# Seven-product scheme for the first group of the mixer's output projection, with borrowed buffers and a merged T tile

A Trainium2 kernel in Tile, reviewed for correctness before it was run.

## The reference

~~~python
import math
import jax, jax.numpy as jnp
from jax import lax
import numpy as np
D_MODEL = 2048
BATCH = 1
SEQ = 256
DEPTH = 1
D_MIX = D_MODEL
D_LRU = D_MIX // 2
D_SC = D_MIX - D_LRU
N_LRU_HEADS = 8
LRU_HEAD_DIM = D_LRU // N_LRU_HEADS
N_SC_HEADS = 8
LRU_CONV_WIDTH = 4
SC_CONV_WIDTH = 3
LRU_C = 8.0
D_FF = 5632
FFN_RESIDUAL_SCALE = 0.5
NORM_EPS = 1e-6
D_IN_PROJ = 2 * D_LRU + 3 * D_SC
kernel_name = "hawk_shortconv_macaron_hybrid"
def rms_norm(x, gain):
    xf = x.astype(jnp.float32)
    var = jnp.mean(xf * xf, axis=-1, keepdims=True)
    return (xf * lax.rsqrt(var + NORM_EPS) * gain.astype(jnp.float32)).astype(x.dtype)
def swiglu_ffn(x, w_gate, w_up, w_down):
    return (jax.nn.silu(x @ w_gate) * (x @ w_up)) @ w_down
def causal_depthwise_conv(x, w):
    K = w.shape[0]
    S = x.shape[1]
    xp = jnp.pad(x, ((0, 0), (K - 1, 0), (0, 0)))
    y = xp[:, 0:S] * w[0]
    for k in range(1, K):
        y = y + xp[:, k:k + S] * w[k]
    return y
def _lru_combine(left, right):
    a_l, b_l = left
    a_r, b_r = right
    return a_l * a_r, a_r * b_l + b_r
def rg_lru(x, w_a, b_a, w_i, b_i, lam):
    Bsz, S, W = x.shape
    xh = x.reshape(Bsz, S, N_LRU_HEADS, LRU_HEAD_DIM)
    r = jax.nn.sigmoid(jnp.einsum('bshi,hij->bshj', xh, w_a) + b_a).reshape(Bsz, S, W)
    i = jax.nn.sigmoid(jnp.einsum('bshi,hij->bshj', xh, w_i) + b_i).reshape(Bsz, S, W)
    log_a = -LRU_C * r.astype(jnp.float32) * jax.nn.softplus(-lam.astype(jnp.float32))
    a = jnp.exp(log_a)
    mult = jnp.sqrt(-jnp.expm1(2.0 * log_a))
    u = mult * (i * x).astype(jnp.float32)
    _, h = lax.associative_scan(_lru_combine, (a, u), axis=1)
    return h.astype(x.dtype)
def setup_inputs(seed: int = 0) -> dict:
    key = jax.random.key(seed)
    ks = jax.random.split(key, 32)
    f32 = jnp.float32
    def normal(k, shape, fan_in):
        return jax.random.normal(k, shape, f32) * (fan_in ** -0.5)
    def gain(k, shape):
        return 1.0 + 0.02 * jax.random.normal(k, shape, f32)
    def small(k, shape):
        return 0.01 * jax.random.normal(k, shape, f32)
    L = DEPTH
    a0 = jax.random.uniform(ks[13], (L, D_LRU), f32, 0.9, 0.999) ** (1.0 / LRU_C)
    lru_lambda = jnp.log(a0) - jnp.log1p(-a0)
    return {
        "x": jax.random.normal(ks[0], (BATCH, SEQ, D_MODEL), f32),
        "ffn1_norm": gain(ks[1], (L, D_MODEL)),
        "ffn1_w_gate": normal(ks[2], (L, D_MODEL, D_FF), D_MODEL),
        "ffn1_w_up": normal(ks[3], (L, D_MODEL, D_FF), D_MODEL),
        "ffn1_w_down": normal(ks[4], (L, D_FF, D_MODEL), D_FF),
        "mix_norm": gain(ks[5], (L, D_MODEL)),
        "w_in": normal(ks[6], (L, D_MODEL, D_IN_PROJ), D_MODEL),
        "lru_conv_w": normal(ks[7], (L, LRU_CONV_WIDTH, D_LRU), LRU_CONV_WIDTH),
        "lru_conv_b": small(ks[8], (L, D_LRU)),
        "lru_w_a": normal(ks[9], (L, N_LRU_HEADS, LRU_HEAD_DIM, LRU_HEAD_DIM), LRU_HEAD_DIM),
        "lru_b_a": small(ks[10], (L, N_LRU_HEADS, LRU_HEAD_DIM)),
        "lru_w_i": normal(ks[11], (L, N_LRU_HEADS, LRU_HEAD_DIM, LRU_HEAD_DIM), LRU_HEAD_DIM),
        "lru_b_i": small(ks[12], (L, N_LRU_HEADS, LRU_HEAD_DIM)),
        "lru_lambda": lru_lambda,
        "sc_conv_w": normal(ks[14], (L, SC_CONV_WIDTH, D_SC), SC_CONV_WIDTH),
        "lru_out_norm": gain(ks[15], (L, D_LRU)),
        "sc_out_norm": gain(ks[16], (L, D_SC)),
        "w_out": normal(ks[17], (L, D_MIX, D_MODEL), D_MIX),
        "ffn2_norm": gain(ks[18], (L, D_MODEL)),
        "ffn2_w_gate": normal(ks[19], (L, D_MODEL, D_FF), D_MODEL),
        "ffn2_w_up": normal(ks[20], (L, D_MODEL, D_FF), D_MODEL),
        "ffn2_w_down": normal(ks[21], (L, D_FF, D_MODEL), D_FF),
        "final_norm": gain(ks[22], (D_MODEL,)),
    }
def reference(x, ffn1_norm, ffn1_w_gate, ffn1_w_up, ffn1_w_down, mix_norm, w_in,
              lru_conv_w, lru_conv_b, lru_w_a, lru_b_a, lru_w_i, lru_b_i, lru_lambda,
              sc_conv_w, lru_out_norm, sc_out_norm, w_out,
              ffn2_norm, ffn2_w_gate, ffn2_w_up, ffn2_w_down, final_norm):
    for l in range(DEPTH):
        x = x + FFN_RESIDUAL_SCALE * swiglu_ffn(rms_norm(x, ffn1_norm[l]),
                                                ffn1_w_gate[l], ffn1_w_up[l], ffn1_w_down[l])
        z = rms_norm(x, mix_norm[l]) @ w_in[l]
        o = 0
        lru_x = z[..., o:o + D_LRU]; o += D_LRU
        lru_gate = z[..., o:o + D_LRU]; o += D_LRU
        sc_b = z[..., o:o + D_SC]; o += D_SC
        sc_c = z[..., o:o + D_SC]; o += D_SC
        sc_x = z[..., o:o + D_SC]
        xc = causal_depthwise_conv(lru_x, lru_conv_w[l]) + lru_conv_b[l]
        h = rg_lru(xc, lru_w_a[l], lru_b_a[l], lru_w_i[l], lru_b_i[l], lru_lambda[l])
        y_lru = h * jax.nn.gelu(lru_gate, approximate=True)
        y_sc = sc_b * causal_depthwise_conv(sc_c * sc_x, sc_conv_w[l])
        y = jnp.concatenate([rms_norm(y_lru, lru_out_norm[l]),
                             rms_norm(y_sc, sc_out_norm[l])], axis=-1)
        x = x + y @ w_out[l]
        x = x + FFN_RESIDUAL_SCALE * swiglu_ffn(rms_norm(x, ffn2_norm[l]),
                                                ffn2_w_gate[l], ffn2_w_up[l], ffn2_w_down[l])
    return rms_norm(x, final_norm)
_drawn_inputs = setup_inputs
def setup_inputs(seed=0):
    import zlib
    import numpy as np
    out = dict(_drawn_inputs(seed))
    spreads = {}
    factors = {'ffn1_norm': 4.861,
     'lru_b_a': 49.762,
     'lru_b_i': 30.866,
     'lru_out_norm': 109.378,
     'sc_out_norm': 110.947,
     'ffn2_norm': 27.404,
     'final_norm': 22.639}
    for name, (base, spread) in spreads.items():
        noise = np.random.default_rng([zlib.crc32(name.encode()), seed]).standard_normal(out[name].shape)
        drawn = base * np.exp(spread * noise) if base else spread * noise
        out[name] = __import__('jax').numpy.asarray(drawn.astype(out[name].dtype))
    for name, factor in factors.items():
        out[name] = (out[name] * factor).astype(out[name].dtype)
    return out
~~~

## The kernel before

This version passed the check below.

Parts that the change does not touch are left out, as marked.

~~~python
import math
from collections import deque
from contextlib import ExitStack
import concourse.bass as bass
import concourse.tile as tile
from concourse import mybir
from concourse._compat import with_exitstack
from concourse.masks import make_identity
F32 = mybir.dt.float32
F32R = mybir.dt.float32r
U16 = mybir.dt.uint16
AF = mybir.ActivationFunctionType
ALU = mybir.AluOpType
AX = mybir.AxisListType
P = 128
D = 2048
S = 256
FF = 5632
NT = S // P
KD = D // P
KF = FF // P
CW = 512
NC_D = D // CW
UK = 4
NH = 8
EPS = 1e-6
SQRT_FLOOR = 2.0**-114
class Engine:
    pinned = False
    def __init__(self, tc, engine):
        self.tc, self.engine = tc, engine
    def __getattr__(self, name):
# ... lines 33 to 37 left out
def hybrid_block(ctx: ExitStack, tc: tile.TileContext, a: dict, out: bass.AP):
# ... lines 39 to 45 left out
    def defer(cost, fn):
        pending.append((cost, fn))
    def flush():
        while pending:
            pending.popleft()[1]()
    def pump(budget):
        owed[0] = min(owed[0], 0.0) + budget
        while pending and owed[0] > 0:
# ... lines 54 to 56 left out
    const = ctx.enter_context(tc.tile_pool(name="const", bufs=1))
    splits = ctx.enter_context(tc.tile_pool(name="splits", bufs=2))
    bigs = ctx.enter_context(tc.tile_pool(name="bigs", bufs=10))
    stream = ctx.enter_context(tc.tile_pool(name="stream", bufs=1, side="right"))
    raws = ctx.enter_context(tc.tile_pool(name="raws", bufs=3, side="right"))
    work = ctx.enter_context(tc.tile_pool(name="work", bufs=2, side="right"))
    psum = ctx.enter_context(tc.tile_pool(name="psum", bufs=8, space=bass.MemoryType.PSUM))
    def bank(name):
        return psum.tile([P, 512], F32, tag="ps", name=name)
    def f32(ap):
        return ap.bitcast(F32)
    xres = stream.tile([P, NT, D], F32, name="xres")
# ... lines 69 to 71 left out
    ident = const.tile([P, P], F32, name="ident")
    make_identity(nc, ident)
    ones = const.tile([P, P], F32, name="ones")
    dve.memset(ones, 1.0)
    vec = {}
    def load_vectors(group, name, engine):
        n = sum(g[2] for g in group)
        rows = const.tile([n, P], F32, name=f"rows_{name}")
        cols = const.tile([P, n], F32, name=f"cols_{name}")
        at = 0
        for key, ap, k in group:
            engine.dma_start(rows[at : at + k, :], ap.rearrange("(r p) -> r p", p=P))
            vec[key] = cols[:, at : at + k]
            at += k
        def turn():
            pv = bank(f"pv_{name}")
            pe.transpose(pv[:, :n], rows, ident[:n, :n])
# ... lines 89 to 92 left out
    root = const.tile([P, 1], F32, name="root")
# ... lines 94 to 119 left out
    def big(name):
        return bigs.tile([P, UK, 2 * S], F32R, tag="big", name=name)
    extra = []
    turn_of = {"split": 0}
    def load(src, name, pieces=((0, UK),), loaded=None, kept=False):
        if kept:
            raw = extra[1].tile([P, UK, CW], F32, tag="kept", name=f"raw_{name}", bufs=2)
        else:
            raw = raws.tile([P, UK, CW], F32, tag="raw", name=f"raw_{name}")
# ... lines 129 to 133 left out
    def splits_of(name):
# ... lines 135 to 139 left out
        hi = pool.tile([P, UK, CW], F32R, tag="hi", name=f"hi_{name}", bufs=bufs)
        lo = pool.tile([P, UK, CW], F32R, tag="lo", name=f"lo_{name}", bufs=bufs)
        return hi, lo, [(hi[:, j, :], lo[:, j, :]) for j in range(UK)]
    def parts_of(raw, name, pieces=((0, 2), (2, UK)), split=None):
        hi, lo, blk = splits_of(name)
        for i, e in pieces:
# ... lines 146 to 152 left out
        return blk
    def unit(src, name):
        return parts_of(load(src, name), name)
    def stationary(tile, t):
        return [(tile[:, j, t * P : (t + 1) * P], tile[:, j, S + t * P : S + (t + 1) * P]) for j in range(UK)]
    mixed, flat = "p (f b) -> p b f", "p (b f) -> p b f"
    pair = const.tile([P, NT, CW], F32, name="pair")
    tasks, moving, sides, seen, held = deque(), deque(), [0], set(), {}
    def part(src, turned):
# ... lines 162 to 165 left out
        return pair[:, sides[0]]
    def join(two, turned):
        tc.keep_in_program_order(act.copy(two.bitcast(U16).rearrange(mixed, b=2), turned.rearrange(flat, b=2)))
        return quad(two)
# ... lines 170 to 180 left out
    def on_the_way():
        return {task[0] for task in tasks} | {entry[1] for entry in moving}
    def multiply(targets, blk, apart=False, middle=None):
        more = dict(skip_group_check=True) if apart else {}
        for ps, st, begin, _ in targets:
# ... lines 186 to 195 left out
    class Norm:
        def __init__(self, name, gain):
            self.name, self.gain = name, gain
            self.xT = [None] * (KD // UK)
            self.ss = work.tile([P, NT, NC_D], F32, tag="ss", name=f"ss_{name}")
        def squares(self, c, engines=(act, act), spare=None):
            for t, engine in enumerate(engines):
# ... lines 203 to 205 left out
                else:
                    junk = work.tile([P, CW], F32, tag="junk", name=f"junk_{self.name}_{c}_{t}", bufs=1)
                    act.activation(junk, x, AF.Square, accum_out=part)
        def turn(self, ks):
            for k in ks:
                pt = bank(f"pt_{self.name}_{k}")[:, :S]
# ... lines 212 to 220 left out
        def cross(self, c, t, room):
            x = xres[:, t, c * CW : (c + 1) * CW]
            place = room(f"cross_{self.name}_{c}_{t}").bitcast(U16)
            def begin():
                return part(x, place)
            def store(two):
                v = join(two, place)
                if t == 0:
                    self.xT[c] = big(f"xT_{self.name}_{c}")
                for j in range(UK):
                    g = self.gain[:, UK * c + j : UK * c + j + 1]
                    hi, lo = (self.xT[c][:, j, o + t * P : o + (t + 1) * P] for o in (0, S))
                    act.activation(hi, v[:, j], AF.Copy, scale=g)
                    dve.scalar_tensor_tensor(lo, v[:, j], g, f32(hi), op0=ALU.mult, op1=ALU.subtract)
            tasks.append(((self.name, c), begin, store))
        def later(self, c, room, last=True):
            if c < NC_D - 1:
                for t in range(NT):
                    self.cross(c, t, room)
            elif last:
                defer(1.6, lambda: self.turn(range(4 * c, 4 * c + 4)))
            defer(0.1, lambda: self.squares(c))
        def factor(self):
            tot = work.tile([P, NT], F32, tag="tot", name=f"tot_{self.name}")
            dve.reduce_sum(tot, self.ss, axis=AX.X)
            self.r = inv_sqrt(tot, D, self.name)
        def rows(self, room):
            pb, dg = bank(f"pb_{self.name}"), room(f"diag_{self.name}")
            for t in range(NT):
                o = slice(t * P, (t + 1) * P)
                dve.tensor_scalar(dg[:, o], ident, self.r[:, t : t + 1], None, op0=ALU.mult)
                pe.matmul(pb[:, o], ones, dg[:, o], start=True, stop=True)
            self.bc = work.tile([P, S], F32, tag="bc", name=f"bc_{self.name}", bufs=1)
            dve.tensor_copy(self.bc, pb[:, :S])
    def inv_sqrt(tot, n, name, w=NT):
        def t(tag):
            return work.tile([P, w], F32, tag=f"{tag}{w}", name=f"{tag}_{name}")
        v, s, y, q, r = (t(tag) for tag in "vsyqr")
        dve.tensor_scalar(v, tot, 1.0 / n, EPS, op0=ALU.mult, op1=ALU.add)
        act.activation(s, v, AF.Sqrt)
        dve.reciprocal(y, s)
        dve.scalar_tensor_tensor(q, y, -0.5, y, op0=ALU.mult, op1=ALU.mult)
        dve.tensor_tensor(q, q, v, op=ALU.mult)
        dve.scalar_tensor_tensor(r, q, 1.5, y, op0=ALU.add, op1=ALU.mult)
        return r
    def inward(w, c0, xT, name, between=None):
        ps = [bank(f"ps_{name}_{t}") for t in range(NT)]
        for u in range(KD // UK):
            blk = unit(w[u * UK * P : (u + 1) * UK * P, c0 : c0 + CW], f"{name}_{u}")
            assert ("nm", u) not in on_the_way()
            multiply([(ps[t], stationary(xT[u], t), u == 0, u == KD // UK - 1) for t in range(NT)], blk)
            pump(1.5)
            if between:
                between(u)
        return ps
    def product(w, c, us, y, name, after=None):
        ps = [bank(f"ps_{name}_{t}") for t in range(NT)]
        cs = slice(c * CW, (c + 1) * CW)
        for i, u in enumerate(us):
            with tc.issue_after(after.ins) if after and i == 0 else ExitStack():
                blk = unit(w[u * UK * P : (u + 1) * UK * P, cs], f"{name}_{u}")
            multiply([(ps[t], stationary(y(u), t), i == 0, i == len(us) - 1) for t in range(NT)], blk)
            pump(1.5)
        return ps
    def seven_of(sf, x0, x1, of, spare, parts, steps=None):
        a21, a22 = of(1, 0), of(1, 1)
        parts = iter(parts)
        def split(i, q):
            hi, lo = next(parts)
            act.copy(hi, q)
            dve.tensor_tensor(lo, q, f32(hi), op=ALU.subtract)
            sf[i] = [(hi[:, j, :], lo[:, j, :]) for j in range(UK)]
        sf.update({0: stationary(x0, 0), 1: stationary(x1, 0), 3: stationary(x1, 1)})
        dve.tensor_tensor(spare, a21, a22, op=ALU.subtract)
        split(4, spare)
        def adds():
            a11 = of(0, 0)
            dve.tensor_tensor(a21, a11, a21, op=ALU.subtract)
            dve.tensor_tensor(a11, spare, a11, op=ALU.subtract)
        def rest():
            if steps is None:
                adds()
            a11, a12 = of(0, 0), of(0, 1)
            split(5, a11)
            split(6, a21)
            dve.tensor_tensor(a12, a12, a11, op=ALU.add)
            split(2, a12)
        if steps is not None:
            steps.extend((adds, rest))
        return rest
    def quad(tile):
        return tile.rearrange("p (j c) -> p j c", j=UK)
    def seven(w, rows, cols, sf, xs, name, keep, done, between=None, ready=None, whole=True, order=False, fourth=False, beside=None):
        a, c, e, d = (bank(f"ps_{name}_{n}") if n != "e" or not beside else None for n in "aced")
        def of(u, n):
            return w[u * UK * P : (u + 1) * UK * P, cols[n] : cols[n] + CW]
        def get(u, n, kept=False):
            return load(of(u, n), f"{name}_{u}{n}", kept=kept)
        def gather(to, u, n):
            nc.gpsimd.dma_start(to, of(u, n).rearrange("(j p) c -> p j c", p=P), accum_op=ALU.add)
        def other(i, u, n):
            return beside.load(i) if beside else get(u, n) if i % 2 == 0 or two else None
        (r0, r1), two = rows, beside or len(xs) > 1
        u0, u1 = (xs[0][0], xs[-1][0]) if xs else (None, None)
        w11, first = ready or (get(r0, 0, True), None)
        w12 = get(r0, 1, True)
        b2, w22, b3 = other(0, u0, 1), get(r1, 1), other(1, u1, 1)
        a2, w21, a3 = other(2, u0, 0), get(r1, 0), other(3, u1, 0)
        def snap(ps, n, sign=1.0):
            s = keep(f"{n}_{name}")
            act.activation(s, ps, AF.Copy, scale=sign)
            return s
        def product_of(i, raw, ps, begin=False, end=True, blk=None):
            multiply([(ps, sf[i], begin, end)], blk or parts_of(raw, f"{name}_p{i}"), True)
        def usual(i, raw, n, *targets):
            if beside:
                beside.multiply(2 * (1 - n) + i, raw)
                return
            blk = parts_of(raw, f"{name}_x{i}{n}")
            targets = [(ps, stationary(xs[i][1], t), b, z) for ps, t, b, z in targets]
            if order and raw is b2:
                for target in targets:
                    multiply([target], blk, True)
                onward()
            else:
                multiply(targets, blk, True)
        product_of(0, w11, a, True, blk=first)
        s1 = None if whole else snap(a, "s1")
        if whole:
            act.copy(d, a)
        def joined(i, more, pinned=False, behind=None):
            hi, lo, blk = splits_of(f"{name}_p{i}")
            halves = [slice(k, k + 2) for k in (0, 2)]
            for o in halves:
                with tc.issue_after(behind.ins) if behind else ExitStack():
                    dve.tensor_tensor(w11[:, o], w11[:, o], more[:, o], op=ALU.add)
                act.copy(hi[:, o], w11[:, o])
            for o in halves:
                ins = dve.tensor_tensor(lo[:, o], w11[:, o], f32(hi[:, o]), op=ALU.subtract)
                if pinned:
                    tc.keep_in_program_order(ins)
            return blk, ins
        blk, lowest = joined(4, w12, order)
        gather(w12, r1, 1)
        product_of(4, w11, c, True, blk=blk)
        s5 = snap(c, "s5")
        if between:
            between(0)
        usual(0, b2, 1, (e, 1, True, not two), (c, 0, False, False))
        if between:
            between(1)
        blk, _ = joined(5, w22, behind=lowest if order else None)
        product_of(5, w11, a, blk=blk)
        u2 = snap(a, "u2", -1.0)
        if fourth:
            gather(w11, r1, 0)
        if between:
            between(2)
        if two:
            usual(1, b3, 1, (e, 1, False, True), (c, 0, False, False))
        if between:
            between(3)
        product_of(6, w12, a)
        u3 = snap(a, "u3", -1.0)
        done(1, 1, e, [u3, s5])
        product_of(2, w22, c)
# ... lines 387 to 396 left out
    def ffn(tag, norm, after, opening=False):
        with (
            tc.tile_pool(name=f"ffn{tag}", bufs=1) as fp,
            tc.tile_pool(name=f"more{tag}", bufs=1, side="right") as mp,
        ):
            extra.extend((fp, mp))
            wg, wu, wd = (a[f"ffn{tag}_w_{s}"][0] for s in ("gate", "up", "down"))
            def keep(name, dt=F32):
                return fp.tile([P, CW], dt, tag="keep", name=name, bufs=13)
# ... lines 406 to 408 left out
            def turn_hidden(u, t, h, again):
                halves = h.bitcast(U16)
                def store(two):
                    if u not in hidden:
                        hidden[u] = big(f"h{tag}_{u}")
# ... lines 414 to 454 left out
            def begin():
# ... lines 456 to 501 left out
                def targets(banks, u, y):
                    return [(banks[t], stationary(y, t), u == 0, u in (0, 3)) for t in range(NT)]
                def parts(m, u):
                    return parts_of(raw[m, u], f"{m}{tag}_0_{u}", split=lambda i: None)
                def scaled(banks):
# ... lines 507 to 619 left out
            def pair_sums(m, n):
# ... lines 621 to 627 left out
                return sh, rest
            def down_pair(m, n, sh, rest):
                side, got = {}, {}
                def update(c, t, *parts):
                    xr = xres[:, t, c * CW : (c + 1) * CW]
                    for p in parts:
                        dve.scalar_tensor_tensor(xr, p, 0.5, xr, op0=ALU.mult, op1=ALU.add)
                class Beside:
                    @staticmethod
                    def load(i):
                        c, u = (0, 3)[i // 2], (m, n)[i % 2]
                        return load(wd[u * UK * P : (u + 1) * UK * P, c * CW : (c + 1) * CW], f"d{tag}_{m}_{c}_{u}")
                    @staticmethod
                    def multiply(i, raw):
                        c, u = (0, 3)[i // 2], (m, n)[i % 2]
                        if u == m:
# ... lines 644 to 648 left out
                        if u == n:
                            for t in range(NT):
                                update(c, t, side[c][t])
                def add(t, b, ps, tiles):
                    got[t, b] = ([] if ps is None else [ps]) + tiles
                    if (0, b) in got and (1, b) in got:
                        for i in range(NT):
                            update(2 - b, i, *got[i, b])
                def within(i):
                    if i == 0:
                        rest()
# ... lines 660 to 666 left out
            def down(last):
# ... lines 668 to 671 left out
                end = last and tag == 2
                def update(c, t, *parts):
                    if end and c == NC_D - 1:
                        after(c, t, *parts)
# ... lines 676 to 700 left out
                def block_sums():
# ... lines 702 to 706 left out
                    )
                def add(t, b, ps, tiles):
                    got[t, b] = [ps] + tiles
                    if (0, b) in got and (1, b) in got:
# ... lines 711 to 717 left out
                add_units(0, [m])
                def within(i):
                    if i == 0:
                        rest.pop()()
# ... lines 722 to 732 left out
            for s in range(5):
                cs = (CW + 2 * s * CW, 2 * CW + 2 * s * CW)
                sg, ahead = {}, []
                def total(ps, tiles):
                    for p in tiles[1:]:
                        dve.tensor_tensor(tiles[0], tiles[0], p, op=ALU.add)
# ... lines 739 to 741 left out
                    return tiles[0]
                def gate(t, n, ps, tiles):
                    g = total(ps, tiles)
                    sg[t, n] = tiles[0] if tiles else keep(f"z{tag}_{s}")
                    act.activation(sg[t, n], g, AF.Silu)
                def up(t, n, ps, tiles):
                    dve.tensor_tensor(sg[t, n], total(ps, tiles), sg[t, n], op=ALU.mult)
                    turn_hidden(1 + 2 * s + n, t, sg[t, n], s != 3)
                def meanwhile(i):
                    if s == 0 and not opening and i in (0, 2):
                        (sums, lambda: normalise(3))[i // 2]()
                    if s in (2, 3) and i == 3:
                        ahead.append(pair_sums(2 * s - 1, 2 * s))
                seven(wg, (0, 1), cs, sf, xs, f"g{tag}_{s}", keep, gate, meanwhile, ready.pop() if ready else None,
                      s > 0 and (tag, s) != (1, 3), s in (2, 3, 4))
                if s in (2, 3):
                    down_pair(2 * s - 1, 2 * s, *ahead.pop())
                seven(wu, (0, 1), cs, sf, xs, f"u{tag}_{s}", keep, up)
                if s in (0, 4):
                    down(s == 4)
            extra.clear()
    def small(name):
        return const.tile([P, NH], F32, name=name)
# ... lines 765 to 783 left out
        dve.tensor_scalar(hbi, vec["lru_b_i"], 0.5, None, op0=ALU.mult)
    n1 = Norm("n1", vec["ffn1_norm"])
    def to_mixer(c, t):
        if t == 0:
            if c == 0:
                held["nm"] = Norm("nm", vec["mix_norm"])
        else:
            held["nm"].later(c, held["keep"])
    ffn(1, n1, to_mixer, True)
    nm = held["nm"]
    with tc.tile_pool(name="mixer", bufs=1) as mp, tc.tile_pool(name="mixw", bufs=2) as mw:
        wgate = {}
        def gate_weights(key, src, room):
            raw = tmp(room, f"gate_{key}", NH * P, bufs=1).rearrange("p (h j) -> p h j", h=NH)
            nc.sync.dma_start(raw, src.rearrange("h i j -> i h j"))
            both = bigs.tile([P, 2, NH, P], F32R, tag="big", name=f"gate_{key}")
            hi, lo = both[:, 0], both[:, 1]
            act.copy(hi, raw)
            dve.tensor_tensor(lo, raw, f32(hi), op=ALU.subtract)
            wgate[key] = (hi, lo)
        yT = []
        acc = mp.tile([P, 2, S], F32, name="acc")
        w_in = a["w_in"][0]
        cw, scw = vec["lru_conv_w"], vec["sc_conv_w"]
        zx, gv, hs, vs, ds, ts, cc, ys, xcs = ({} for _ in range(9))
        def tmp(tag, name, w=S, dt=F32, bufs=2):
            return mw.tile([P, w], dt, tag=tag, name=f"{tag}_{name}", bufs=bufs)
        def wide(name, pad=0):
            room = tmp("wide" if pad else "g", name, UK * (S + (3 if pad else 0)), bufs=1)
            room = room[:, : UK * (S + pad)].rearrange("p (j s) -> p j s", j=UK)
            if pad:
                nc.gpsimd.memset(room[:, :, :pad], 0.0)
            return room
        def scaled(ps, t, name, tag="tok"):
            h = tmp(tag, name, CW, bufs=3 if tag == "tok" else 2)
            act.activation(h, ps[t], AF.Copy, scale=nm.r[:, t : t + 1])
            return h
        def across(tiles, room, then, now=False):
            def store(t, h):
                pad = room.shape[2] - S
                to = room[:, :, pad + t * P : pad + (t + 1) * P].bitcast(U16)
                of = h.bitcast(U16).rearrange("p (b j f) -> p b j f", b=2, j=UK)
                tc.keep_in_program_order(act.copy(to.rearrange("p j (f b) -> p b j f", b=2), of))
            def begin(ts):
                return [part(tiles[t], tiles[t].bitcast(U16)) for t in ts]
            def end(ts):
                for t in ts:
                    store(t, tiles[t])
                if NT - 1 in ts:
                    then()
            for ts in [range(NT)] if now else [[t] for t in range(NT)]:
                tasks.append((("in", len(tasks)), lambda ts=ts: begin(ts), lambda _, ts=ts: end(ts)))
            if now:
                while moving or len(tasks) > 1:
                    onward()
                onward()
        def conv_lru(q):
            z = zx.pop(q)
            xc = tmp("xc", q, bufs=3)
            act.activation(
                xc, z[:, :S], AF.Identity, scale=cw[:, q : q + 1], bias=vec["lru_conv_b"][:, q : q + 1]
            )
            for kk in range(1, 4):
                w1 = cw[:, 8 * kk + q : 8 * kk + q + 1]
                dve.scalar_tensor_tensor(xc, z[:, kk : kk + S], w1, xc, op0=ALU.mult, op1=ALU.add)
            xcs[q] = xc
        def gates(q):
            xc = xcs.pop(q)
            xs = tmp("xs", q, 2 * S, F32R)
            act.copy(xs[:, :S], xc)
            dve.tensor_tensor(xs[:, S:], xc, f32(xs[:, :S]), op=ALU.subtract)
            th = {}
            for g, hb in (("a", hba), ("i", hbi)):
                hi, lo = wgate[g]
                pg = bank(f"pgate_{g}_{q}")
                pe.matmul(pg[:, :S], hi[:, q, :], xs[:, :S], start=True, stop=False)
                pe.matmul(pg[:, :S], hi[:, q, :], xs[:, S:], start=False, stop=False)
                pe.matmul(pg[:, :S], lo[:, q, :], xs[:, :S], start=False, stop=True)
                th[g] = tmp(f"th{g}", q, bufs=1)
                act.activation(th[g], pg[:, :S], AF.Tanh, bias=hb[:, q : q + 1], scale=0.5)
            T = hs[q]
            sp = sp2[:, q : q + 1]
            act.activation(T, th["a"], AF.Tanh, bias=sp, scale=sp)
            v = vs[q // 4][:, (q % 4) * S : (q % 4 + 1) * S]
            dve.scalar_tensor_tensor(v, th["i"], 1.0, xc, op0=ALU.add, op1=ALU.mult)
        def roots(half):
            T = ts[half]
            d = tmp("d", half, 4 * S, bufs=1)
            dve.tensor_scalar(d, T, 1.0, None, op0=ALU.add)
            dve.tensor_scalar(T, T, SQRT_FLOOR, None, op0=ALU.max)
            act.activation(T, T, AF.Sqrt)
            ds[half] = d
        def inverse(q):
            d = ds[q // 4][:, (q % 4) * S : (q % 4 + 1) * S]
            dve.reciprocal(d, d)
        def drive(half):
            T, v, d = ts[half], vs[half], ds[half]
            dve.tensor_tensor(v, v, d, op=ALU.mult)
            dve.tensor_tensor(v, v, T, op=ALU.mult)
            dve.tensor_scalar(d, d, 2.0, -1.0, op0=ALU.mult, op1=ALU.add)
        def scan(q):
            o = slice((q % 4) * S, (q % 4 + 1) * S)
            d, v = ds[q // 4][:, o], vs[q // 4][:, o]
            dve.tensor_tensor_scan(hs[q], d, v, 0.0, op0=ALU.mult, op1=ALU.add)
        def finish(y, k, gain, grp, first):
            sq = tmp("ysq", k)
            act.activation(sq, y, AF.Square)
            ac = acc[:, grp, :]
            if first:
                dve.tensor_copy(ac, sq)
            else:
                dve.tensor_tensor(ac, ac, sq, op=ALU.add)
            hi, lo = yT[k // UK][:, k % UK, :S], yT[k // UK][:, k % UK, S:]
            act.activation(hi, y, AF.Copy, scale=gain)
            dve.scalar_tensor_tensor(lo, y, gain, f32(hi), op0=ALU.mult, op1=ALU.subtract)
        def gelu(q):
            g = gv.pop(q)
            g2 = tmp("g2", q)
            act.activation(g2, g, AF.Square)
            act.activation(g2, g2, AF.Copy, scale=0.044715, bias=1.0)
            dve.tensor_tensor(g2, g2, g, op=ALU.mult)
            act.activation(g2, g2, AF.Tanh, scale=math.sqrt(2.0 / math.pi))
            dve.scalar_tensor_tensor(g2, g2, 1.0, g, op0=ALU.add, op1=ALU.mult)
            dve.scalar_tensor_tensor(g2, g2, 0.5, hs.pop(q), op0=ALU.mult, op1=ALU.mult)
            finish(g2, q, vec["lru_out_norm"][:, q : q + 1], 0, q == 0)
        def conv_short(q):
            z = cc.pop(q)
            y = tmp("y", q, bufs=8)
            act.activation(y, z[:, :S], AF.Copy, scale=scw[:, q : q + 1])
            for kk in range(1, 3):
                w1 = scw[:, 8 * kk + q : 8 * kk + q + 1]
                dve.scalar_tensor_tensor(y, z[:, kk : kk + S], w1, y, op0=ALU.mult, op1=ALU.add)
            ys[q] = y
        def lru_x(ps, half):
            qs = range(4 * half, 4 * half + 4)
            room = wide(f"x{half}", 3)
            def then():
                ts[half] = tmp("T", half, 4 * S)
                vs[half] = tmp("v", half, 4 * S, bufs=1)
                defer(1.5, lambda: None)
                for f, q in enumerate(qs):
                    zx[q] = room[:, f]
                    hs[q] = ts[half][:, f * S : (f + 1) * S]
                    defer(1.2, lambda q=q: conv_lru(q))
                    defer(0.8, lambda q=q: gates(q))
                defer(1.2, lambda: roots(half))
                for q in qs:
                    defer(1.7, lambda q=q: inverse(q))
                defer(2.8, lambda: drive(half))
                for q in qs:
                    defer(0.6, lambda q=q: scan(q))
            across([scaled(ps, t, f"x{half}{t}") for t in range(NT)], room, then)
        def lru_gate(ps, half):
            room = wide(f"g{half}")
            def then():
                for f in range(4):
                    q = 4 * half + f
                    gv[q] = room[:, f]
                    defer(1.9, lambda q=q: gelu(q))
            across([scaled(ps, t, f"g{half}{t}") for t in range(NT)], room, then)
        def sc_c(ps, half):
            cc["c", half] = [scaled(ps, t, f"{half}{t}", "ctok") for t in range(NT)]
        def sc_x(ps, half):
            room = wide(f"sx{half}", 2)
            tiles = []
            for t, c in enumerate(cc.pop(("c", half))):
                h = tmp("tok", f"sx{half}{t}", CW, bufs=3)
                dve.scalar_tensor_tensor(h, ps[t], nm.r[:, t : t + 1], c, op0=ALU.mult, op1=ALU.mult)
                tiles.append(h)
            def then():
                for f in range(4):
                    q = 4 * half + f
                    cc[q] = room[:, f]
                    defer(1.5, lambda q=q: conv_short(q))
            across(tiles, room, then)
        def sc_b(ps, half):
            room = wide(f"b{half}")
            def then():
                if any(4 * half + f not in ys for f in range(4)):
                    flush()
                for f in range(4):
                    q = 4 * half + f
                    y = ys.pop(q)
                    dve.tensor_tensor(y, room[:, f], y, op=ALU.mult)
                    defer(0.8, lambda q=q, y=y: finish(y, NH + q, vec["sc_out_norm"][:, q : q + 1], 1, q == 0))
            across([scaled(ps, t, f"b{half}{t}") for t in range(NT)], room, then, half == 1)
        def row_factor(u):
            if u == 1:
                flush()
                nm.factor()
        order = [
            (lru_x, 0, 0), (lru_x, 0, 1), (sc_c, 3, 0), (lru_gate, 1, 0), (sc_x, 4, 0),
            (lru_gate, 1, 1), (sc_c, 3, 1), (sc_x, 4, 1), (sc_b, 2, 0), (sc_b, 2, 1),
        ]
        for i, (use, piece, half) in enumerate(order):
            between = row_factor if i == 0 else None
            ps = inward(w_in, piece * (D // 2) + half * CW, nm.xT, f"in_{piece}_{half}", between)
            if i == 0:
                gate_weights("a", a["lru_w_a"][0], "d")
                gate_weights("i", a["lru_w_i"][0], "v")
                yT += [big(f"yT_{u}") for u in range(KD // UK)]
            use(ps, half)
        n2 = Norm("n2", vec["ffn2_norm"])
        w_out, turn = a["w_out"][0], held["turn"]
        rs = []
        for c, g in [(0, 0), (1, 0), (0, 1), (2, 0), (1, 1), (3, 0), (2, 1), (3, 1)]:
            cs = slice(c * CW, (c + 1) * CW)
            if c == 0 and g == 1:
                flush()
            ps = product(w_out, c, (2 * g, 2 * g + 1), yT.__getitem__, f"o{c}_{g}", turn if (c, g) == (0, 1) else None)
            if c == 0:
                pst = bank(f"pst_{g}")
                for t in range(NT):
                    pe.matmul(
                        pst[:, t : t + 1], acc[:, g, t * P : (t + 1) * P], ones[:, :1], start=True, stop=True
                    )
                tot = work.tile([P, NT], F32, tag="tot", name=f"tot_y{g}")
                dve.tensor_copy(tot, pst[:, :NT])
                rs.append(inv_sqrt(tot, D // 2, f"y{g}"))
            for t in range(NT):
                xr = xres[:, t, cs]
                dve.scalar_tensor_tensor(xr, ps[t], rs[g][:, t : t + 1], xr, op0=ALU.mult, op1=ALU.add)
            if g == 1:
                n2.later(c, lambda name: tmp("T", name, 4 * S)[:, :CW], False)
    fss = const.tile([P, NT, NC_D + 1], F32, name="fss")
    ov = out.rearrange("(t p) d -> p t d", p=P)
    def last(c, t, ps=None):
        if c == 0 and t == 0:
            held["fin"] = bigs.tile([P, D], F32, tag="big", name="fin")
            nc.scalar.dma_start(held["fin"], a["final_norm"].partition_broadcast(P))
        fin = held["fin"]
        cs = slice(c * CW, (c + 1) * CW)
        xr = xres[:, t, cs]
        part = fss[:, t, c : c + 1]
        junk = work.tile([P, CW], F32, tag="junk", name=f"junk_f_{c}_{t}", bufs=1)
        if ps is None:
            act.activation(junk, xr, AF.Square, accum_out=part)
        else:
            cut = CW // 2
            for o in (slice(0, cut), slice(cut, CW)):
                dve.scalar_tensor_tensor(xr[:, o], ps[:, o], 0.5, xr[:, o], op0=ALU.mult, op1=ALU.add)
            act.activation(junk[:, :cut], xr[:, :cut], AF.Square, accum_out=part)
            rest = fss[:, t, NC_D : NC_D + 1]
            dve.scalar_tensor_tensor(
                pair[:, t, :cut], xr[:, cut:], 1.0, xr[:, cut:], op0=ALU.mult, op1=ALU.mult, accum_out=rest
            )
            dve.scalar_tensor_tensor(held[t], rest, 1.0 / D, held[t], op0=ALU.mult, op1=ALU.add)
        def single(tag):
            return work.tile([P, 1], F32, tag=tag, name=f"{tag}_{t}")
        if c < NC_D - 1:
            dve.scalar_tensor_tensor(xr, xr, -0.5, fin[:, cs], op0=ALU.mult, op1=ALU.mult)
            if c == NC_D - 2:
                pre = held[t] = single("pre")
# ... lines 1037 to 1049 left out
        for engine, begin, end in ((dve, 0, 256), (act, 256, 768), (dve, 1536, 2048), (dve, 768, 1536)):
            o = slice(begin, end)
            queue = nc.scalar if engine is act and t == NT - 1 else nc.sync
            xo = xres[:, t, o]
            if begin == D - CW:
                dve.scalar_tensor_tensor(xo, xo, r, fin[:, o], op0=ALU.mult, op1=ALU.mult)
            elif engine is act:
                act.activation(xo, xo, AF.Copy, scale=r)
            else:
                dve.tensor_scalar(xo, xo, r, None, op0=ALU.mult)
            queue.dma_start(ov[:, t, o], xo)
    ffn(2, n2, last)
_INS = [
    "x", "ffn1_norm", "ffn1_w_gate", "ffn1_w_up", "ffn1_w_down", "mix_norm", "w_in",
    "lru_conv_w", "lru_conv_b", "lru_w_a", "lru_b_a", "lru_w_i", "lru_b_i", "lru_lambda",
    "sc_conv_w", "lru_out_norm", "sc_out_norm", "w_out",
    "ffn2_norm", "ffn2_w_gate", "ffn2_w_up", "ffn2_w_down", "final_norm",
]
def kernel(**inputs):
# ... lines 1069 to 1075 left out
    for name in _INS:
        v = _np.ascontiguousarray(inputs[name])
        arrays[f"in_{name}_dram"] = v
        args[name] = nc.dram_tensor(
            f"in_{name}_dram", v.shape, _mybir.dt.from_np(v.dtype), kind="ExternalInput"
        ).ap()
    o = nc.dram_tensor("out_0_dram", (1, S, D), F32, kind="ExternalOutput").ap()
# ... lines 1083 to 1087 left out
~~~

## The change

The mixer's output projection forms the LRU half of `y @ w_out` for columns 2 and 3 with the kernel's existing seven-product routine in place of eight block products. The short-convolution products for columns 0 and 1 run beside it, so loads and splits stay covered. Working space comes from buffers that are idle by then: `v`, `d`, `tok`, `ctok`, `g`, five `big` slots, and one double-width `T` tile that replaces two single ones. The load that had to follow the last transpose is now the first load of the new block.

~~~diff
--- before.py
+++ after.py
@@ -272,14 +272,13 @@
             pump(1.5)
             if between:
                 between(u)
         return ps
-    def product(w, c, us, y, name, after=None):
+    def product(w, c, us, y, name):
         ps = [bank(f"ps_{name}_{t}") for t in range(NT)]
         cs = slice(c * CW, (c + 1) * CW)
         for i, u in enumerate(us):
-            with tc.issue_after(after.ins) if after and i == 0 else ExitStack():
-                blk = unit(w[u * UK * P : (u + 1) * UK * P, cs], f"{name}_{u}")
+            blk = unit(w[u * UK * P : (u + 1) * UK * P, cs], f"{name}_{u}")
             multiply([(ps[t], stationary(y(u), t), i == 0, i == len(us) - 1) for t in range(NT)], blk)
             pump(1.5)
         return ps
     def seven_of(sf, x0, x1, of, spare, parts, steps=None):
@@ -309,9 +308,9 @@
             steps.extend((adds, rest))
         return rest
     def quad(tile):
         return tile.rearrange("p (j c) -> p j c", j=UK)
-    def seven(w, rows, cols, sf, xs, name, keep, done, between=None, ready=None, whole=True, order=False, fourth=False, beside=None):
+    def seven(w, rows, cols, sf, xs, name, keep, done, between=None, ready=None, whole=True, order=False, fourth=False, beside=None, first_load=None):
         a, c, e, d = (bank(f"ps_{name}_{n}") if n != "e" or not beside else None for n in "aced")
         def of(u, n):
             return w[u * UK * P : (u + 1) * UK * P, cols[n] : cols[n] + CW]
         def get(u, n, kept=False):
@@ -321,9 +320,10 @@
         def other(i, u, n):
             return beside.load(i) if beside else get(u, n) if i % 2 == 0 or two else None
         (r0, r1), two = rows, beside or len(xs) > 1
         u0, u1 = (xs[0][0], xs[-1][0]) if xs else (None, None)
-        w11, first = ready or (get(r0, 0, True), None)
+        with tc.issue_after(first_load.ins) if first_load else ExitStack():
+            w11, first = ready or (get(r0, 0, True), None)
         w12 = get(r0, 1, True)
         b2, w22, b3 = other(0, u0, 1), get(r1, 1), other(1, u1, 1)
         a2, w21, a3 = other(2, u0, 0), get(r1, 0), other(3, u1, 0)
         def snap(ps, n, sign=1.0):
@@ -804,9 +804,9 @@
         yT = []
         acc = mp.tile([P, 2, S], F32, name="acc")
         w_in = a["w_in"][0]
         cw, scw = vec["lru_conv_w"], vec["sc_conv_w"]
-        zx, gv, hs, vs, ds, ts, cc, ys, xcs = ({} for _ in range(9))
+        zx, gv, hs, vs, ds, ts, cc, ys, xcs, both = ({} for _ in range(10))
         def tmp(tag, name, w=S, dt=F32, bufs=2):
             return mw.tile([P, w], dt, tag=tag, name=f"{tag}_{name}", bufs=bufs)
         def wide(name, pad=0):
             room = tmp("wide" if pad else "g", name, UK * (S + (3 if pad else 0)), bufs=1)
@@ -917,9 +917,10 @@
         def lru_x(ps, half):
             qs = range(4 * half, 4 * half + 4)
             room = wide(f"x{half}", 3)
             def then():
-                ts[half] = tmp("T", half, 4 * S)
+                both["T"] = both.get("T") or tmp("T", "both", 8 * S, bufs=1)
+                ts[half] = both["T"][:, half * 4 * S : (half + 1) * 4 * S]
                 vs[half] = tmp("v", half, 4 * S, bufs=1)
                 defer(1.5, lambda: None)
                 for f, q in enumerate(qs):
                     zx[q] = room[:, f]
@@ -985,27 +986,99 @@
             use(ps, half)
         n2 = Norm("n2", vec["ffn2_norm"])
         w_out, turn = a["w_out"][0], held["turn"]
         rs = []
-        for c, g in [(0, 0), (1, 0), (0, 1), (2, 0), (1, 1), (3, 0), (2, 1), (3, 1)]:
-            cs = slice(c * CW, (c + 1) * CW)
-            if c == 0 and g == 1:
-                flush()
-            ps = product(w_out, c, (2 * g, 2 * g + 1), yT.__getitem__, f"o{c}_{g}", turn if (c, g) == (0, 1) else None)
-            if c == 0:
-                pst = bank(f"pst_{g}")
+        def group_factor(g):
+            pst = bank(f"pst_{g}")
+            for t in range(NT):
+                pe.matmul(pst[:, t : t + 1], acc[:, g, t * P : (t + 1) * P], ones[:, :1], start=True, stop=True)
+            tot = work.tile([P, NT], F32, tag="tot", name=f"tot_y{g}")
+            dve.tensor_copy(tot, pst[:, :NT])
+            rs.append(inv_sqrt(tot, D // 2, f"y{g}"))
+        def onto(c, g, t, *parts):
+            xr = xres[:, t, c * CW : (c + 1) * CW]
+            for p in parts:
+                dve.scalar_tensor_tensor(xr, p, rs[g][:, t : t + 1], xr, op0=ALU.mult, op1=ALU.add)
+        def column_done(c):
+            n2.later(c, lambda name: tmp("tok", name, CW, bufs=3), False)
+        def whole_product(c, g):
+            ps = product(w_out, c, (2 * g, 2 * g + 1), yT.__getitem__, f"o{c}_{g}")
+            if len(rs) == g:
+                group_factor(g)
+            for t in range(NT):
+                onto(c, g, t, ps[t])
+            if g == 1:
+                column_done(c)
+        def first_group_sums():
+            rows = [tmp(tag, "yv", 4 * S, bufs=1) for tag in "vd"]
+            for i in range(2):
+                y = f32(yT[i])
                 for t in range(NT):
-                    pe.matmul(
-                        pst[:, t : t + 1], acc[:, g, t * P : (t + 1) * P], ones[:, :1], start=True, stop=True
+                    dve.tensor_tensor(
+                        quad(rows[t][:, i * CW : (i + 1) * CW]),
+                        y[:, :, t * P : (t + 1) * P], y[:, :, S + t * P : S + (t + 1) * P], op=ALU.add,
                     )
-                tot = work.tile([P, NT], F32, tag="tot", name=f"tot_y{g}")
-                dve.tensor_copy(tot, pst[:, :NT])
-                rs.append(inv_sqrt(tot, D // 2, f"y{g}"))
-            for t in range(NT):
-                xr = xres[:, t, cs]
-                dve.scalar_tensor_tensor(xr, ps[t], rs[g][:, t : t + 1], xr, op0=ALU.mult, op1=ALU.add)
-            if g == 1:
-                n2.later(c, lambda name: tmp("T", name, 4 * S)[:, :CW], False)
+            so, two = {}, [big(f"xs_o_{i}") for i in range(2)]
+            rest = seven_of(
+                so, yT[0], yT[1],
+                lambda t, i: quad(rows[t][:, i * CW : (i + 1) * CW]),
+                quad(tmp("tok", "yspare", CW, bufs=3)),
+                [(b[:, :, o : o + P], b[:, :, o + P : o + S]) for b in two for o in (0, S)],
+            )
+            return so, rest
+        class Given:
+            def __init__(self, **tiles):
+                self.tiles = tiles
+            def tile(self, shape, dt, tag, name, bufs):
+                return self.tiles[tag].pop(0) if tag == "kept" else self.tiles[tag]
+        def first_group_block(so, rest):
+            side = {}
+            class Beside:
+                @staticmethod
+                def load(i):
+                    c, u = i // 2, 2 + i % 2
+                    return load(w_out[u * UK * P : (u + 1) * UK * P, c * CW : (c + 1) * CW], f"o{c}_{u}")
+                @staticmethod
+                def multiply(i, raw):
+                    c, u = i // 2, 2 + i % 2
+                    if u == 2:
+                        side[c] = [bank(f"ps_o{c}_{t}") for t in range(NT)]
+                    blk = parts_of(raw, f"o{c}_{u}")
+                    multiply([(side[c][t], stationary(yT[u], t), u == 2, u == 3) for t in range(NT)], blk, True)
+                    pump(1.5)
+                    if u == 3:
+                        if len(rs) == 1:
+                            group_factor(1)
+                        for t in range(NT):
+                            onto(c, 1, t, side[c][t])
+                        column_done(c)
+            def keep(name):
+                if name.startswith("u3"):
+                    return tmp("g", name, UK * S, bufs=1)[:, :CW]
+                return tmp("ctok", name, CW)
+            def add(t, n, ps, tiles):
+                onto(2 + n, 0, t, *([] if ps is None else [ps]), *tiles)
+            def within(i):
+                if i == 0:
+                    rest()
+            count = turn_of["split"]
+            turn_of["split"] = 0
+            extra.extend((
+                Given(hi=big("hi_o"), lo=big("lo_o")),
+                Given(kept=[f32(big("kept_o")), tmp("T", "kept", 8 * S, bufs=1).rearrange("p (j c) -> p j c", j=UK)]),
+            ))
+            seven(
+                w_out, (0, 1), (2 * CW, 3 * CW), so, [], "ob", keep, add, within, fourth=True, beside=Beside, first_load=turn,
+            )
+            extra.clear()
+            turn_of["split"] = count
+        whole_product(0, 0)
+        sums_of_first = first_group_sums()
+        whole_product(1, 0)
+        flush()
+        first_group_block(*sums_of_first)
+        for c in (2, 3):
+            whole_product(c, 1)
     fss = const.tile([P, NT, NC_D + 1], F32, name="fss")
     ov = out.rearrange("(t p) d -> p t d", p=P)
     def last(c, t, ps=None):
         if c == 0 and t == 0:
~~~

## The check

The check is the build for the chip, then a run in the instruction-level simulator with its race detector on. The run must end, and the outputs must be finite and agree with the reference within bounds. The ways it can end:

A. it passes
B. a data race: two accesses to the same memory (SBUF, PSUM or DRAM) that nothing orders, a PSUM bank conflict among them
C. a semaphore race: a wait that different increments can meet, or an increment or clear that is not ordered with a wait and can change what the wait sees
D. deadlock or hang: instructions wait on each other for ever, whether the build finds the cycle, the simulator stops, or the run times out
E. NaN or inf turns up in an output or on the way
F. wrong values: finite, but they differ from the reference by more than the check allows
G. a read of memory that was never written or still holds another tile's data, or an access out of bounds
H. the build refuses the kernel: no space, an operand or instruction that the hardware rules do not allow, or a check of the builder such as low-precision accumulation
I. the chip stops the program with an error

## The review, before the run

**Algebra and coverage.** `of(t, i)` gives token half t and K unit i, which matches `a21, a22 = of(1, 0), of(1, 1)`.
- P0+P5+P6 reduces to A21·W11 − A22·(W11+W12+W22). Its negation plus P4 is A21·W12 + A22·W22, which is what `done(1, 1, e, [u3, s5])` delivers.
- The same expansion gives C12 from `u2` and `c`. C21 follows once `gather(w11, r1, 0)` adds W21.
- Columns 0 and 1 get group 0 from `whole_product` and group 1 from `Beside`. Columns 2 and 3 get group 0 from `add` and group 1 from `whole_product(c, 1)`. Each (c, g) pair occurs once.
- `rs[0]` and `rs[1]` are each built once, through `len(rs) == g` and `len(rs) == 1`, before any `onto` that uses them.

**Readiness.** `first_group_sums` follows `whole_product(0, 0)`, whose matmuls already read `yT[0]` and `yT[1]`. All the gelus, and therefore all the scans on `v` and `d`, are emitted by then. `flush()` still precedes every read of `yT[2]`, `yT[3]` and `acc[:, 1]`.

**`big` slots (10).**
- Live in the block: `yT` 4, `xs_o` 2, `hi_o`, `lo_o`, `kept_o`, and `xT_n2_0`. That is exactly 10.
- `xT_n2_1` is the eleventh. It can be stored only after `column_done(1)`, late in `seven`.
- `yT[0]` serves only `sf[0]` there, so its slot is free long before. Everything the eleventh tile waits on is earlier in the code, so no cycle appears.

**Other slots.**
- `T`: one tile of 8·S replaces two of 4·S, so space is unchanged. `kept` waits for the last gelu.
- `tok` (3): `yspare` plus two crosses; `yspare` dies in `rest()`.
- `ctok` (2): `s5` and `u2`. `g` (1): `u3`. The snaps visible on the whole path need no more.
- `raws` (3): six loads, consumed in an order that frees slots in load order. The existing `down_pair` uses the same pattern.
- `Given` returns the same `hi`/`lo` tile every time. Tile orders its rewrites by access history, so it behaves like a pool with one slot.

**Views and rules.** `f32(big("kept_o"))` makes both the load and the accumulating DMA plain fp32, with no cast to F32R. The parts `o:o+P` and `o+P:o+S` fill all 512 columns of each `xs_o`. Inside `Beside`, the names `load` and `multiply` resolve to the outer functions. The local `both` in `gate_weights` does not touch the dict.

**Ordering.** `issue_after` points at a transpose emitted earlier, so its edge does not point forward and likely closes no cycle. The pending crosses at mixer exit should be column 2's, as before.

**PSUM, least trusted.** `whole` defaults to True, so `act.copy(d, a)` seeds bank `d` and a later matmul without start adds to it. The Trainium skill's PSUM page says ScalarE writes do not set the written bits. The bank's last matmul user must therefore have covered all 512 columns. `pst_0` (2 columns) and the `pgate` banks (256 columns) leave a bank unfit.
- First-write order is in_2_1 ×2, o0 ×2, pst_0, o1 ×2, a, d.
- With rotation, `d` takes the bank eight tiles back, that of `ps_in_2_1_0`, which is fully written. Handing out banks in order of release gives the same answer.
- `pst_1` is followed by six full banks. Its own bank then goes to a product that begins with start, either o2 or the first FFN2 products. FFN2's `whole` flags should therefore hold.
- A lowest-free-bank policy could place `d` on `pst_0`'s bank, and the result would be finite but wrong. The existing `(tag, s) != (1, 3)` exception may mark a case of this kind.

**Numerics.** Sums mix token halves before the per-token factor is applied. Early tokens have smaller `h`, perhaps by a factor of five. With hi/lo products this stays near fp32 accuracy.

Peak use is 3 + 2 + 1 banks plus the neighbouring products, within 8.

Chances: A 0.68, B 0.02, C 0.01, D 0.08, E 0.01, F 0.12, G 0.03, H 0.04, I 0.01.

Forecast: A.

## The result

The version passed the check. It also gave the right result on a Trainium2 chip.

## Which parts matter

Each of these was run through the same check:

- the change without its part at lines 276 to 276 (from `def product(w, c, us, y, name, after=None):`) of the kernel before: passed the check

## Why

The version passed, and it also gave the right result on a Trainium2 chip. The points below come from the printed code, except where they lean on lines left out.

**The seeded bank.** `whole` keeps its default, so `act.copy(d, a)` puts the first product into bank `d`, and a later matmul evidently adds to it (those lines are left out). The sum survives only if the written-bits of all 512 columns of that bank are set. `pst_0` begins with `start=True` and writes two columns, so it leaves the rest of its bank clear. Had `d` taken that bank, most columns would have been overwritten and the `A11·W11` term lost: finite, wrong values. The simulator follows these bits and the outputs agreed. The review's bank count gives a fitting reason, but no run shows which bank `d` got.

**Products.** The four operands are A21−A22, A21−A22−A11, A11−A21 and A12+A21−A22−A11. With the running sums in `w11` and `w12`, `u3 + s5` is A21·W12 + A22·W22, and `c + u2` is A11·W12 + A12·W22. The factor is applied last, in `onto`, per token row, so mixing token halves before it is harmless. Swapping the indices in `lambda t, i: quad(rows[t][:, i * CW : (i + 1) * CW])` would give wrong values.

**Buffers taken over.** `first_group_sums` writes the `v` and `d` slots and reads `yT[0]` and `yT[1]`, so scans and gelus must already be emitted. Last of the `order` list, `sc_b` for half 1 runs with `now` set, and its `then` flushes unless `ys` holds that half's entries. Those entries come from `conv_short`, deferred behind every scan and gelu in one first-in, first-out queue. The second kept buffer reuses tag `T` with `bufs=1`; its load waits for the last reader of the merged tile, which is earlier in the code.

**Group 1.** `flush()` stands before `first_group_block`, so the deferred `finish` calls write `yT[2]`, `yT[3]` and `acc[:, 1]` before `Beside.multiply` and `group_factor(1)` read them. If any were still deferred then, those reads could come before the writes in program order.

**Slots of `big`.** Four `yT`, two `xs_o`, `hi_o`, `lo_o`, `kept_o` and `xT_n2_0` are ten tiles for ten slots, though not all are live at once. `xT_n2_0` is first written after `column_done(0)`, which `usual(1, b3, 1, ...)` reaches after `product_of(0, ...)` and `product_of(5, ...)`, the last printed uses of `yT[0]` and `xs_o_0`. `xT_n2_1` is first written later still, after `column_done(1)`, so it can take a slot whose last use is earlier in the code.

**Types.** `f32(big("kept_o"))` matters. The Trainium skill's DMA page says a float32r destination makes the transfer a cast, which only GpSimd may issue. Without the bitcast, the ordinary load of that buffer would become a cast.

**State shared with FFN2.** `extra.clear()` removes the two `Given` objects. If they stayed, `extra[1]` in FFN2 would be the `Given` whose `kept` list is spent, and the next `pop(0)` would fail while the kernel is built.

**Order hint.** `turn` is read from `held` before the block and names an instruction traced earlier, so `tc.issue_after(first_load.ins)` cannot point forward.

The run without the part at line 276 settles little. By its location it restores only a signature whose `after` argument nothing then uses. None of the slips named here was run. The body of `onward`, part of `splits_of` and the tail of `seven` are left out.

## On a chip

The chip run closes the main question for this version: the result was right on a Trainium2. The PSUM page of the Trainium skill says the written-bits persist across executes and kernels, so the seeded bank is sound on a chip whatever ran before only if this kernel's own earlier matmuls set all its bits. That they do is inferred from the code, and how often or after what other kernel the chip run was made is not shown.

## The review in hindsight

The forecast was right. The step that decided it was following the seeded bank `d` back through the first-write order to a fully written bank, while naming `pst_0` as the one that would have broken it. The algebra holds, and so does the conclusion on `big` slots, though the ten tiles listed are not all live at once: `yT[0]` and `xs_o_0` have had their last printed use before `xT_n2_0` is written.

Three supports were weaker than they read. "consumed in an order that frees slots in load order" is not exact: the load order is `b2, w22, b3`, but `w22` is read again by `product_of(2, w22, c)` after `usual(1, b3, 1, ...)`, so `b3` is free first. It does no harm, because nothing before those reads needs a later load.

"Early tokens have smaller `h`, perhaps by a factor of five" was given without its working. The direction has lines behind it: the scan starts from 0.0, and its input is scaled by the root of 1 − a² with a near one. The factor was not derived.

"All the gelus, and therefore all the scans" was drawn from the matmuls reading `yT`. The `ys` test in `sc_b` together with the first-in, first-out queue shows it more directly, as far as the printed lines go.

## What to carry to other kernels

When a routine that seeds a PSUM bank from ScalarE is called from a new place, list the matmuls that last used each bank and how many columns they wrote: a two-column product that begins with start leaves the rest of the bank's bits clear. When a block borrows another stage's buffers, find the line that puts that stage's last access earlier in program order, and count every live tile of the tag at the fullest moment. Check that shared lists and counters are put back before the next user.
